# A change to a kernel

A Trainium2 kernel in raw Bass. Each change is traced through the code before it is run; then its result is given, and at the end why.

## The inputs

From the reference program:

~~~python
D_MODEL = 1024
BATCH = 1
SEQ = 512
DEPTH = 4
DEC_BATCH = 8
DEC_SEQ = 4
PAST_LEN = 256
PAGE_SIZE = 128
N_MIXERS = 3
N_HG_LAYERS = (DEPTH + 2) // 3
N_AT_LAYERS = (DEPTH + 1) // 3
N_RW_LAYERS = DEPTH // 3
HG_HEADS = 8
HG_DK = 128
HG_DV = D_MODEL // HG_HEADS
HG_FDIM = HG_HEADS * HG_DK
HG_CHUNK = 64
HG_F_MIN = 1e-30
AT_HEADS = 8
AT_HD = D_MODEL // AT_HEADS // 2
AT_QBLK = 128
SUBLN_EPS = 1e-5
RW_HEAD = 64
RW_HEADS = D_MODEL // RW_HEAD
RW_DECAY_LORA = 64
RW_AAA_LORA = 64
RW_GATE_LORA = 128
RW_GN_EPS = 64e-5
D_FF = 256 * ((8 * D_MODEL + 3 * 256 - 1) // (3 * 256))
RMS_EPS = 1e-6
kernel_name = 'hybrid_hgrn2_diffattn_rwkv7_decode_step'
~~~

The reference program's inputs, by name, type and shape:

~~~text
x_prompt: float32 [1, 512, 1024]
x_sample: float32 [8, 4, 1024]
cache_k: float32 [1, 20, 128, 8, 128]
cache_v: float32 [1, 20, 128, 8, 128]
page_table: int32 [8, 2]
state_hgrn: float32 [2, 8, 8, 128, 128]
state_rwkv: float32 [1, 8, 16, 64, 64]
state_shift: float32 [1, 8, 1024]
norm_mix: float32 [4, 1024]
norm_ffn: float32 [4, 1024]
final_norm: float32 [1024]
ffn_w_in: float32 [4, 1024, 5632]
ffn_w_out: float32 [4, 2816, 1024]
hg_w_in: float32 [2, 1024, 4096]
hg_lb_raw: float32 [4, 1024]
hg_norm: float32 [2, 1024]
hg_w_out: float32 [2, 1024, 1024]
at_w_in: float32 [1, 1024, 3072]
at_lam: float32 [1, 4, 64]
at_subln: float32 [1, 128]
at_w_out: float32 [1, 1024, 1024]
rw_mix: float32 [1, 6, 1024]
rw_w_rkv: float32 [1, 3, 1024, 1024]
rw_w0: float32 [1, 1024]
rw_w1: float32 [1, 1024, 64]
rw_w2: float32 [1, 64, 1024]
rw_a0: float32 [1, 1024]
rw_a1: float32 [1, 1024, 64]
rw_a2: float32 [1, 64, 1024]
rw_g1: float32 [1, 1024, 128]
rw_g2: float32 [1, 128, 1024]
rw_k_k: float32 [1, 1024]
rw_k_a: float32 [1, 1024]
rw_r_k: float32 [1, 16, 64]
rw_ln_w: float32 [1, 1024]
rw_ln_b: float32 [1, 1024]
rw_w_o: float32 [1, 1024, 1024]
~~~

## The kernel

This version passes the check below. Parts that the changes do not touch are left out, as marked.

~~~python
import math
from contextlib import ExitStack
import numpy as np
import concourse.bass as bass
from concourse import mybir
F32 = mybir.dt.float32
I32 = mybir.dt.int32
F32R = mybir.dt.float32r
ALU = mybir.AluOpType
ACT = mybir.ActivationFunctionType
AX = mybir.AxisListType
D = 1024
P = 128
KC = D // P
# ... lines 15 to 17 left out
NT = NP_TOK + NS_TOK
HALF = NT // 2
# ... lines 20 to 22 left out
FU = FC // 2
HU = 2 * FU + KC
SLOTS = 4
SLOT = FU * P
HEADS = 8
# ... lines 28 to 35 left out
HD = 64
# ... lines 37 to 153 left out
def build(nc, T, depth=DEPTH):
    UB = unit_bases(depth)
    with ExitStack() as ctx:
        def sb(name, shape, dt=F32):
            return ctx.enter_context(nc.sbuf_tensor(name, shape, dt))
        S = Semaphores(nc, ctx)
# ... lines 160 to 164 left out
        ring = sb("ring", [P, SLOTS * SLOT])
# ... lines 166 to 189 left out
        def acc(k):
            return PS[:, 2 * k:2 * k + 2, 0:HALF]
        def halves(ap):
            return ap.rearrange("p (a t) -> p a t", a=2)
# ... lines 194 to 196 left out
        cell = sb("cell", [P, 64])
        ar = Arena(arena_r, SPLIT)
        hh, hl = (ar.take(KC * NT) for _ in range(2))
        wh = [ar.take(SLOT) for _ in range(2)]
        wl = [ar.take(SLOT) for _ in range(2)]
        shared = ar.at
        wh3, wl3 = wh + [ar.take(D)], wl + [ar.take(D)]
# ... lines 204 to 247 left out
        c_nm, c_ls, c_rl = ([cell[:, o + 2 * n:o + 2 * n + 2] for n in range(2)] for o in (20, 24, 28))
        c_ssq, c_std, c_rs = (cell[:, o:o + 6] for o in (36, 42, 48))
        c_snm, c_sls, c_srl, c_sco = (cell[:, o:o + 2] for o in (54, 56, 58, 60))
# ... lines 251 to 257 stand in the diff
        rw_hwa, rw_hg = ar.take(NT), ar.take(NT)
        rw_sh = ar.take(KC * 9)
        rw_ls, rw_lg = ([ar.take(P) for _ in range(2)] for _ in range(2))
        rw_lw = rw_R[:, 4 * NT:4 * NT + KC * 256]
        MW = N2 * C2
        rw_p, rw_bc, rw_kn, rw_pp, rw_rn, rw_k2, rw_be, rw_pi = (
# ... lines 264 to 284 left out
        ar = Arena(ring, (out2 + 2) * SLOT)
        ar.take(out2 * SLOT)
        rw_st0, rw_st = ([ar.take(N2 * HD) for _ in range(2)] for _ in range(2))
        rw_sq = ar.take(NT)
# ... lines 289 to 296 stand in the diff
        SMP_MM = ("y", "xy", "hw", "u", "ut")
# ... lines 298 to 308 left out
        def upto(steps, step, h):
            return h * len(steps) + steps.index(step) + 1
# ... lines 311 to 313 left out
        def of_pair(area, h, t0=0, t1=NT):
            return area[:, h * NT + t0:h * NT + t1]
# ... lines 316 to 340 left out
        def _(sp):
            sp.dma_start(vec[:, :], T["vec"]).then_inc(S("x_in0"), 16)
            sp.dma_start(ring[:, 0:D], T["w_mix0"][0, :, :]).then_inc(S("slot_in0"), 16)
            for c in range(KC):
                cs = slice(c * NT, (c + 1) * NT)
                sp.dma_start(X[:, cs], T["x"][:, cs]).then_inc(S(("x_in0", "x_in1", "x_in2")[(c + 1) // 3]), 16)
                if c == 1:
                    sp.dma_start(ring[:, SLOT:SLOT + D], T["w_mix0"][1, :, :]).then_inc(S("slot_in1"), 16)
# ... lines 349 to 413 left out
            def rwkv_units(layer):
                src, base = T[f"w_mix{layer}"], UB[layer, "mix"]
                for n in range(3 * HEADS):
# ... lines 417 to 419 left out
                    sp.dma_start(ring[:, u % 4 * SLOT:u % 4 * SLOT + D], src[row, :, :]).then_inc(S(f"slot_in{u % 4}"), 16)
# ... lines 421 to 451 left out
        def _(pe):
# ... lines 453 to 489 left out
            def block_product(a, w, c, hi, lo, start, stop):
                ws = slice(c * P, (c + 1) * P)
                for n, (part, rhs) in enumerate(((wh3[w], hi), (wh3[w], lo), (wl3[w], hi))):
                    for hf in range(2):
                        o = c * NT + hf * HALF
                        mm = pe.matmul(PS[:, 2 * a + hf, 0:HALF], part[:, ws], rhs[:, o:o + HALF],
                                       start=start and n == 0, stop=stop and n == 2)
                return mm
# ... lines 498 to 535 left out
            def hgrn(layer):
# ... lines 537 to 539 left out
                def project(h, first, last, head0=False):
                    for n in range(first, last):
                        k, c = n // KC, n % KC
                        if c == 0:
                            pe.wait_ge(S(L + before[k]), h + 1)
                            pe.wait_ge(S(L + "wl"), h * 4 + (KC * j + k + 1))
                        if head0 and k == 0:
                            pe.wait_ge(S(L + "hl"), 2 * KC * j + c + 1)
# ... lines 548 to 625 left out
                def out_block(m, c):
                    if c == 0:
                        pe.wait_ge(S(L + "x"), m + KC * j + 1)
                        pe.wait_ge(S(L + "wl"), 4 * HEADS * (j + 1) + KC * j + m + 1)
                    if m == 0:
                        pe.wait_ge(S(L + "hl"), 2 * KC * j + KC + c + 1)
# ... lines 632 to 833 left out
            def rwkv(layer):
# ... lines 835 to 837 left out
                def unit_block(n, c):
                    k, h = n // HEADS, n % HEADS
                    if c == 0:
                        pe.wait_ge(S("rw_wl"), n + 1)
                        if n >= 2:
                            pe.wait_ge(S("rw_ev"), n - 1)
                    if h == 0 or n == 1:
                        pe.wait_ge(S("rw_hl"), KC * k + c + 1)
# ... lines 846 to 853 left out
                def over_tokens(a, w, src):
                    for hf in range(2):
                        mm = pe.matmul(PS[:, 2 * a + hf, 0:HALF], w, src[:, hf * HALF:(hf + 1) * HALF], start=True, stop=True)
                    return mm
# ... lines 858 to 881 left out
                def hidden_wa():
                    pe.wait_ge(S("rw_xm"), KC + 2)
                    pe.wait_ge(S("rw_lw_in"), 16)
                    for c in range(KC):
                        for hf in range(2):
                            o = c * NT + hf * HALF
                            pe.matmul(PS[0:HD, 4 + hf, 0:HALF], rw_lw[:, c * 256:c * 256 + HD], rw_K[:, o:o + HALF],
                                      start=c == 0, stop=c == KC - 1)
                            mm = pe.matmul(PS[HD:P, 4 + hf, 0:HALF], rw_lw[:, c * 256 + HD:c * 256 + P], rw_V[:, o:o + HALF],
                                           start=c == 0, stop=c == KC - 1)
                    mm.then_inc(S("rw_lora_mm"), 1)
                def hidden_g():
                    pe.wait_ge(S("rw_xm"), KC + 3)
                    for c in range(KC):
                        for hf in range(2):
                            o = c * NT + hf * HALF
                            mm = pe.matmul(PS[:, 6 + hf, 0:HALF], rw_lw[:, c * 256 + P:(c + 1) * 256], rw_K[:, o:o + HALF],
                                           start=c == 0, stop=c == KC - 1)
                    mm.then_inc(S("rw_lora_mm"), 1)
                def key_norm(n, a):
                    pe.wait_ge(S("rw_prep_ev"), upto(PREP_EV, "kn_sq", n))
                    if n:
                        pe.wait_ge(S("rw_masked"), upto(MASKED, "smp", n - 1))
                    over_tokens(a, blocks, rw_rn[n % 2]).then_inc(S("rw_prep_mm"), 1)
                def decay(n, a):
                    if n:
                        pe.wait_ge(S("rw_prep_ev"), upto(PREP_EV, "kn_rt", n))
                    else:
                        pe.wait_ge(S("rw_hidden"), 3)
                    pe.wait_ge(S(f"rw_ls_in{n % 2}"), 32 * (n // 2 + 1))
                    over_tokens(a, rw_ls[n % 2][0:HD, :], rw_hwa[0:HD, :]).then_inc(S("rw_prep_mm"), 1)
                def rate(n, a):
                    pe.wait_ge(S("rw_prep_ev"), upto(PREP_EV, "w", n))
                    over_tokens(a, rw_ls[n % 2][HD:P, :], rw_hwa[HD:P, :]).then_inc(S("rw_prep_mm"), 1)
                def bonus(n, a):
# ... lines 917 to 919 left out
                    over_tokens(a, blocks, of_pair(rw_K, n)).then_inc(S("rw_prep_mm"), 1)
                def matrix(n, k):
                    s = n % 2
                    if k == 0:
                        pe.wait_ge(S("rw_prep"), upto(PREP, "ops", n))
                        pe.wait_ge(S("rw_prep_ev"), upto(PREP_EV, "a", n))
                        if n >= 2:
                            pe.wait_ge(S("rw_gn_ev"), upto(GN_EV, "rt", n - 2))
# ... lines 928 to 931 left out
                    pairs = ((rw_be[s], rw_pp[s]), (rw_pp[s], rw_be[s]), (rw_k2[s], rw_pp[s]),
                             (rw_be[s], of_pair(rw_R, n)), (rw_k2[s], of_pair(rw_R, n)))
# ... lines 934 to 962 left out
                def sample_inverse(h):
                    s = h % 2
                    pe.wait_ge(S("rw_s_inv"), 2 * h + 1)
                    if h:
                        pe.wait_ge(S("rw_state"), h)
# ... lines 968 to 1014 left out
                def sample_state(h):
                    s = h % 2
                    pe.wait_ge(S("rw_vx"), h + 1)
                    pe.wait_ge(S("rw_st"), N2 * (h + 1))
                    pe.wait_ge(S("rw_op_ev"), h + 1)
                    for hd in rw_heads:
                        mm = pe.matmul(PS[hd, 5, :], rw_tms[s][hd, 2 * HD:3 * HD], rw_vx[s][hd, :], start=True, stop=True)
                    mm.then_inc(S("rw_dss_mm"), 1)
                def mean(g):
                    pe.wait_ge(S("rw_o_ev"), g + 1)
                    if g < HEADS - 1:
                        pe.wait_ge(S("rw_tm_ev"), upto(TM, "tms", g + 1))
# ... lines 1027 to 1039 stand in the diff
                    r = of_pair(rw_R, h)
                    def level(lv, *more_products):
# ... lines 1042 to 1049 left out
                    def level_2(lv):
# ... lines 1051 to 1053 left out
                        elif h:
                            pe.wait_ge(S("rw_o_ev"), h)
# ... lines 1056 to 1065 left out
                    if more:
                        key_norm(n, 0)
# ... lines 1068 to 1101 left out
                    if former:
# ... lines 1103 to 1127 left out
                    sample_turn(h)
                    pe.wait_ge(S("rw_st"), N2 * (h + 1))
# ... lines 1130 to 1155 stand in the diff
                    unit_block(0, c)
                    if c:
# ... lines 1158 to 1166 left out
                for step, a, n in ((key_norm, 2, 17), (decay, 3, 18), (rate, 2, 19), (bonus, 3, 20)):
# ... lines 1168 to 1171 left out
                pe.wait_ge(S("rw_ev"), 3 * HEADS)
                for k in range(6):
# ... lines 1174 to 1179 stand in the diff
                        out_block(m, c)
                out_block(0, KC - 1)
# ... lines 1182 to 1190 left out
        def _(act):
# ... lines 1192 to 1195 left out
            def root(name, a):
                act.wait_ge(S("norm_ssq"), nth(name) + 1)
                act.activation(halves(rstd[:, :]), acc(a), ACT.Sqrt, scale=1.0 / D, bias=scratch[:, 0:1])\
                   .then_inc(S("norm_rms"), 1)
            def folded_root(name):
                act.wait_ge(S("norm_ssq"), nth(name) + 1)
                act.activation(rstd[:, 0:NT // 4], PS[:, 0, 0:NT // 4], ACT.Sqrt, scale=1024.0 / D, bias=scratch[:, 1:2])\
                   .then_inc(S("norm_rms"), 1)
            def high(L, gain, src, dst, c):
                act.activation(dst[:, c * NT:(c + 1) * NT], src[:, c, :], ACT.Copy, scale=vec3[:, gain, c:c + 1])\
                   .then_inc(S(L + "hh"), 1)
            def done(ubase, i, k):
                act.wait_ge(S("unit_done"), i * 4 + (ubase + k + 1))
            def hg_split(layer, h, n):
# ... lines 1210 to 1212 left out
                act.activation(wh[n % 2][:, 0:D], ring[:, k * SLOT:k * SLOT + D], ACT.Copy).then_inc(S("hg_wh"), 1)
            def at_split(layer, h, n):
                u = UB[layer, "mix"] + n
                act.wait_ge(S(f"slot_in{u % 4}"), h * 16 + 16 * (u // 4 + 1))
                act.activation(wh3[n][:, 0:D], ring[:, u % 4 * SLOT:u % 4 * SLOT + D], ACT.Copy).then_inc(S("at_wh"), 1)
            def rw_split(layer, n):
                u = UB[layer, "mix"] + n
                act.wait_ge(S(f"slot_in{u % 4}"), 16 * (u // 4 + 1))
                act.activation(wh[n % 2][:, 0:D], ring[:, u % 4 * SLOT:u % 4 * SLOT + D], ACT.Copy).then_inc(S("rw_wh"), 1)
# ... lines 1222 to 1341 left out
            def attention(layer):
# ... lines 1343 to 1347 left out
                def out_split(m):
                    u = UB[layer, "out"] + m
                    act.wait_ge(S(f"slot_in{u % 4}"), 16 * (u // 4 + 1))
                    act.wait_ge(S(f"last_in{u % 4}"), 16 * (m // 4 + 1))
                    act.activation(wh[m % 2][:, 0:D], ring[:, u % 4 * SLOT:u % 4 * SLOT + D], ACT.Copy).then_inc(S("at_wh"), 1)
                def out_high(c):
                    act.activation(hh[:, c * NT:(c + 1) * NT], o3[:, c, :], ACT.Copy).then_inc(S("at_hh"), 1)
                def mix(h, more):
# ... lines 1356 to 1414 left out
                    act.activation(c_std, c_ssq, ACT.Sqrt, scale=1.0 / P, bias=c_sub).then_inc(S("at_std"), 1)
# ... lines 1416 to 1426 left out
                for m in range(KC):
                    act.wait_ge(S("unit_done"), UB[layer, "out"] + m + 1)
                    if m < KC - 2:
                        out_split(m + 2)
# ... lines 1431 to 1434 left out
            def rwkv(layer):
# ... lines 1436 to 1438 left out
                def high_part(src, c):
                    act.activation(hh[:, c * NT:(c + 1) * NT], of_pair(src, c), ACT.Copy).then_inc(S("rw_hh"), 1)
                def unit(n):
# ... lines 1442 to 1446 left out
                    act.activation(halves(of_pair((rw_R, rw_K, rw_V)[n // HEADS], n % HEADS)), acc(n % 2), ACT.Copy)\
                       .then_inc(S("rw_ev"), 1)
                def key_square(n):
                    act.wait_ge(S("rw_prep"), upto(PREP, "kn", n))
# ... lines 1451 to 1459 stand in the diff
                        act.wait_ge(S("rw_state"), n - 1)
                    act.activation(halves(rw_p[n % 2]), acc(a), ACT.Sigmoid, bias=vec3[:, V_W0, n:n + 1]).then_inc(S("rw_prep_ev"), 1)
                def rate(n, a):
                    act.wait_ge(S("rw_prep_mm"), upto(PREP_MM, "a", n))
                    act.activation(halves(rw_be[n % 2]), acc(a), ACT.Sigmoid, bias=vec3[:, V_A0, n:n + 1]).then_inc(S("rw_prep_ev"), 1)
                def exps(n):
                    s = n % 2
                    act.wait_ge(S("rw_prep"), upto(PREP, "bc", n))
                    act.activation(rw_p[s], rw_bc[s], ACT.Exp, scale=-KAPPA)
                    act.activation(rw_pi[s], rw_bc[s], ACT.Exp, scale=KAPPA)
                    act.activation(rw_pp[s], rw_pp[s], ACT.Exp, scale=-KAPPA).then_inc(S("rw_prep_ev"), 1)
# ... lines 1471 to 1494 left out
                def sample_hw(h):
# ... lines 1496 to 1499 left out
                    act.activation(both_sides(rw_wr[h % 2], 1), by_sample(of_pair(rw_R, h, NP_TOK, NT)), ACT.Copy)
# ... lines 1501 to 1509 left out
                def centre_square(g):
                    act.wait_ge(S("rw_oc"), g + 1)
                    act.wait_ge(S("rw_yb"), g)
# ... lines 1513 to 1522 stand in the diff
                    def state(c):
# ... lines 1524 to 1529 left out
                        key_square(n)
# ... lines 1531 to 1538 stand in the diff
                    if more:
                        decay(n, 0)
# ... lines 1541 to 1547 left out
                    if more:
                        exps(n)
                    act.wait_ge(S("rw_y_mm"), INV * h + INV)
                    act.activation(rw_hv[s], PS[:, 6, :], ACT.Copy)
                    if former:
                        gates(g)
                    level(h, 5)
                    if former:
                        centre_square(g)
                    act.wait_ge(S("rw_post_mm"), 2 * h + 1)
# ... lines 1558 to 1565 stand in the diff
                    for c in range(1, 5):
                        state(c)
# ... lines 1568 to 1575 left out
                    act.activation(in_order(of_pair(rw_R, h, 0, NP_TOK)), two_banks(4, 1), ACT.Copy).then_inc(S("rw_op_ev"), 1)
                    act.wait_ge(S("rw_o_mm"), h + 1)
                    act.activation(by_sample(of_pair(rw_R, h, NP_TOK, NT)), both_sides(PS[:, 7, 0:2 * NS_TOK], 1), ACT.Copy).then_inc(S("rw_o_ev"), 1)
                def out_split(m):
# ... lines 1580 to 1586 stand in the diff
                unit(0)
                unit(1)
# ... lines 1589 to 1591 left out
                act.activation(halves(rw_hwa[0:HD, :]), PS[0:HD, 4:6, 0:HALF], ACT.Tanh).then_inc(S("rw_hidden"), 1)
                act.activation(halves(rw_hwa[HD:P, :]), PS[HD:P, 4:6, 0:HALF], ACT.Copy).then_inc(S("rw_hidden"), 1)
                unit(4)
                act.activation(halves(rw_hg), acc(3), ACT.Sigmoid).then_inc(S("rw_hidden"), 1)
                for n in range(5, 2 * HEADS + 1):
                    if n % HEADS == HEADS - 1:
                        act.wait_ge(S("rw_xm"), KC + 3 + n // HEADS + 1)
                        for c in range(KC):
# ... lines 1600 to 1602 left out
                                act.wait_ge(S("unit_done"), base + n + 1)
                            high_part(rw_V, c)
# ... lines 1605 to 1611 stand in the diff
                rate(0, 2)
                exps(0)
                for n in range(20, 3 * HEADS):
                    unit(n)
                matrix(0)
# ... lines 1617 to 1641 stand in the diff
            for c in range(KC):
                if c < 2:
# ... lines 1644 to 1646 left out
                high("hg_", V_MIX, x3, hh, c)
# ... lines 1648 to 1655 left out
        def _(dve):
            def factor(name):
                dve.wait_ge(S("norm_rms"), nth(name) + 1)
                dve.reciprocal(rstd[:, :], rstd[:, :])
                dve.drain()
            def folded_factor(name):
                dve.wait_ge(S("norm_rms"), nth(name) + 1)
                dve.reciprocal(rstd[:, 0:NT // 4], rstd[:, 0:NT // 4]).then_inc(S("fin_r"), 1)
# ... lines 1664 to 1672 left out
            def low(L, count, gain, src, hi, lo, c):
                cs = slice(c * NT, (c + 1) * NT)
                dve.wait_ge(S(L + "hh"), count + c + 1)
                dve.scalar_tensor_tensor(lo[:, cs], src[:, c, :], vec3[:, gain, c:c + 1], hi[:, cs].bitcast(F32),
                                         ALU.mult, ALU.subtract).then_inc(S(L + "hl"), 1)
            def hg_rest(layer, h, n):
                k = (UB[layer, "mix"] + n) % 4
                dve.wait_ge(S("hg_wh"), h * 4 + (KC * (layer // 3) + n + 1))
                dve.tensor_tensor(wl[n % 2][:, 0:D], ring[:, k * SLOT:k * SLOT + D],
                                  wh[n % 2][:, 0:D].bitcast(F32), ALU.subtract).then_inc(S("hg_wl"), 1)
            def at_rest(layer, h, n):
                u = UB[layer, "mix"] + n
                dve.wait_ge(S("at_wh"), h * 3 + (n + 1))
                dve.tensor_tensor(wl3[n][:, 0:D], ring[:, u % 4 * SLOT:u % 4 * SLOT + D],
                                  wh3[n][:, 0:D].bitcast(F32), ALU.subtract).then_inc(S("at_wl"), 1)
            def rw_rest(layer, n):
                u = UB[layer, "mix"] + n
                dve.wait_ge(S("rw_wh"), n + 1)
                dve.tensor_tensor(wl[n % 2][:, 0:D], ring[:, u % 4 * SLOT:u % 4 * SLOT + D],
                                  wh[n % 2][:, 0:D].bitcast(F32), ALU.subtract).then_inc(S("rw_wl"), 1)
            def ff_rest(layer, i, n, width):
                k = (UB[layer, "ff"] + n) % 4
                dve.wait_ge(S("ff_wh"), i * 4 + (2 * HU * layer + n + 1))
                dve.tensor_tensor(wl[n % 2][:, 0:width], ring[:, k * SLOT:k * SLOT + width],
                                  wh[n % 2][:, 0:width].bitcast(F32), ALU.subtract).then_inc(S("ff_wl"), 1)
# ... lines 1698 to 1717 left out
            def feed_forward(layer):
                base = UB[layer, "ff"]
                for s in range(2):
# ... lines 1721 to 1751 left out
                    for m in range(KC):
                        dve.wait_ge(S("unit_done"), base + n0 + m + 1)
                        xm = halves(X[:, m * NT:(m + 1) * NT])
                        dve.tensor_tensor(xm, xm, acc(2 + m % 2), ALU.add).then_inc(S("ff_x"), 1)
# ... lines 1756 to 1759 left out
            def hgrn(layer):
# ... lines 1761 to 1786 left out
                def mix(h, more):
# ... lines 1788 to 1805 left out
                    for n in range(LEVELS):
# ... lines 1807 to 1810 left out
                        else:
# ... lines 1812 to 1825 left out
                            dve.tensor_tensor(kv[:, :, 0, :], kv[:, :, 0, :],
                                              dv[:, :, 1:2].to_broadcast([P, m, blk]), ALU.mult).then_inc(S(L + "lvl"), 1)
# ... lines 1828 to 1902 left out
            def add_rows(L, h, base, d, accs, layer=None):
                if layer is not None:
                    ff_rest(layer, 0, 0, D)
                for m in range(KC):
# ... lines 1907 to 1911 left out
                    dve.tensor_tensor(xm, xm, acc(accs[m % len(accs)]), ALU.add).then_inc(S(L + "x"), 1)
# ... lines 1913 to 1919 left out
            def attention(layer):
# ... lines 1921 to 1938 left out
                def key_evict(h, first=False):
# ... lines 1940 to 1942 left out
                    dve.tensor_tensor(halves(at_k), acc(1), halves(rstd[:, :]), ALU.mult).then_inc(S("at_ev_k"), 1)
# ... lines 1944 to 1952 left out
                def mix(h, more):
# ... lines 1954 to 1973 left out
                    def out_rest(m):
                        u = UB[layer, "out"] + m
                        dve.wait_ge(S("at_wh"), 3 * HEADS + m + 1)
                        dve.tensor_tensor(wl[m % 2][:, 0:D], ring[:, u % 4 * SLOT:u % 4 * SLOT + D],
                                          wh[m % 2][:, 0:D].bitcast(F32), ALU.subtract).then_inc(S("at_wl"), 1)
                    def out_low(c):
                        cs = slice(c * NT, (c + 1) * NT)
                        dve.wait_ge(S("at_hh"), KC + c + 1)
                        dve.tensor_tensor(hl[:, cs], O[:, cs], hh[:, cs].bitcast(F32), ALU.subtract).then_inc(S("at_hl"), 1)
# ... lines 1983 to 1994 left out
                    dve.tensor_tensor(halves(at_v), acc(0), halves(rstd[:, :]), ALU.mult).then_inc(S("at_ev_v"), 1)
# ... lines 1996 to 2038 left out
                    else:
                        out_low(KC - 1)
                        for m in range(KC):
# ... lines 2042 to 2047 left out
                            dve.tensor_tensor(xm, xm, acc(m % 4), ALU.add).then_inc(S("at_x"), 1)
# ... lines 2049 to 2058 left out
            def rwkv(layer):
# ... lines 2060 to 2064 left out
                def every(mask):
                    return mask.unsqueeze(1).to_broadcast([P, N2, C2])
# ... lines 2067 to 2071 left out
                def mixed(mix, dst, c):
                    return dve.scalar_tensor_tensor(of_pair(dst, c), o3[:, c, :], vec3[:, V_RWMIX + mix, c:c + 1], h3[:, c, :],
                                                    ALU.mult, ALU.add)
                def low_part(src, k, c):
                    cs = slice(c * NT, (c + 1) * NT)
                    dve.wait_ge(S("rw_hh"), KC * k + c + 1)
# ... lines 2078 to 2090 stand in the diff
                    dve.tensor_tensor_scan(rw_bc[s], const("reset"), rw_p[s], 0.0, ALU.mult, ALU.add)
                    dve.drain()
                    dve.tensor_tensor(rw_pp[s], rw_bc[s], rw_p[s], ALU.subtract).then_inc(S("rw_prep"), 1)
                def rates(n):
                    s = n % 2
# ... lines 2096 to 2101 stand in the diff
                    dve.tensor_tensor(rw_be[s], rw_be[s], rw_kn[s], ALU.mult)
                    dve.drain()
                    dve.scalar_tensor_tensor(k, of_pair(rw_R, n), gain(V_RK, n), rw_k2[s], ALU.mult, ALU.mult)\
                       .then_inc(S("rw_prep"), 1)
                def operands(n):
                    s = n % 2
                    r = of_pair(rw_R, n)
                    dve.drain()
                    dve.wait_ge(S("rw_prep_ev"), upto(PREP_EV, "exps", n))
# ... lines 2111 to 2114 left out
                def bonus(n, a):
                    dve.wait_ge(S("rw_prep_mm"), upto(PREP_MM, "bonus", n))
                    dve.tensor_tensor(halves(of_pair(rw_K, n)), acc(a), halves(of_pair(rw_V, n)), ALU.mult).then_inc(S("rw_prep"), 1)
# ... lines 2118 to 2120 left out
                def ends(n):
# ... lines 2122 to 2124 left out
                    for dst, src in ((rw_bc[s], rw_k2[s]), (rw_kn[s], rw_be[s])):
                        dve.tensor_tensor(chunks(dst[:, 0:NP_TOK], N2, C2), chunks(src[:, 0:NP_TOK], N2, C2),
                                          pc.to_broadcast([P, N2, C2]), ALU.mult)
                        last = dve.tensor_tensor(chunks(dst[:, NP_TOK:NT], NB, TB), chunks(src[:, NP_TOK:NT], NB, TB),
                                                 pcs.to_broadcast([P, NB, TB]), ALU.mult)
# ... lines 2130 to 2175 left out
                def spread(dst, src):
                    return dve.tensor_tensor(dst.rearrange("p (b v) -> p b v", b=NB), src.unsqueeze(1).to_broadcast([P, NB, HD]),
                                             const("bmask2").unsqueeze(2).to_broadcast([P, NB, HD]), ALU.mult)
                def sample_state(h):
                    s = h % 2
                    st3 = rw_st0[s].rearrange("p (b v) -> p b v", b=NB)
                    dve.wait_ge(S("rw_dss_mm"), h + 1)
                    dve.tensor_tensor(st3, st3, chunk_ends(h)[1].to_broadcast([P, NB, HD]), ALU.mult)
                    dve.drain()
                    dve.tensor_tensor(rw_st0[s], rw_st0[s], PS[:, 5, :], ALU.add).then_inc(S("rw_state"), 1)
                def centred(g):
                    o = halves(of_pair(rw_R, g))
                    dve.wait_ge(S("rw_gn_mm"), upto(GN_MM, "mu", g))
# ... lines 2189 to 2204 stand in the diff
                    more, former = n < HEADS, g >= 0
                    if more:
# ... lines 2207 to 2210 left out
                    sample_masked(h)
# ... lines 2212 to 2225 stand in the diff
                        decays(n)
                    if former:
# ... lines 2228 to 2232 left out
                    dve.tensor_tensor(mat(rw_at[s]), eye, pc.to_broadcast([P, N2, C2]), ALU.mult)
# ... lines 2234 to 2238 left out
                    r = in_order(of_pair(rw_R, h, 0, NP_TOK))
# ... lines 2240 to 2242 left out
                    if former:
                        normed(g)
# ... lines 2245 to 2248 left out
                    elif former:
                        gated(g)
                    dve.wait_ge(S("rw_smp_ev"), upto(SMP_EV, "ut", h))
                    spread(rw_vx[s], rw_tms[s][:, 0:HD]).then_inc(S("rw_vx"), 1)
# ... lines 2253 to 2260 stand in the diff
                def normed_input(c):
# ... lines 2262 to 2264 left out
                for c in range(KC):
# ... lines 2266 to 2268 left out
                    dve.tensor_tensor(o3[:, c, 1:NP_TOK], h3[:, c, 0:NP_TOK - 1], h3[:, c, 1:NP_TOK], ALU.subtract)
# ... lines 2270 to 2272 left out
                    dve.tensor_tensor(os_[:, :, 1:TB], hs[:, :, 0:TB - 1], hs[:, :, 1:TB], ALU.subtract)
                    dve.tensor_tensor(os_[:, :, 0], vec3[:, V_SHIFT:V_SHIFT + NB, c], hs[:, :, 0], ALU.subtract)
                    if c:
                        low_part(rw_K, 0, c - 1)
                    dve.drain()
                    mixed(0, rw_K, c).then_inc(S("rw_xm"), 1)
                low_part(rw_K, 0, KC - 1)
# ... lines 2280 to 2290 left out
                mix_all(4, rw_V)
# ... lines 2292 to 2295 left out
                mix_all(1, rw_V)
# ... lines 2297 to 2300 left out
                for c in range(KC):
                    low_part(rw_V, 1, c)
                rw_rest(layer, 9)
                mix_all(2, rw_V)
# ... lines 2305 to 2307 left out
                for c in range(KC):
                    low_part(rw_V, 2, c)
# ... lines 2310 to 2317 stand in the diff
                rates(0)
# ... lines 2319 to 2331 left out
                masked(0, "rbt", rw_zkt, 2, 0, "strict")
# ... lines 2333 to 2352 stand in the diff
                    dve.tensor_tensor(xm, xm, acc((0, 3, 1, 2)[m % 4]), ALU.add).then_inc(S("rw_x"), 1)
                    after_mixer(layer, m)
                dve.wait_ge(S("rw_sh_out"), 16)
            def lower_bounds():
# ... lines 2357 to 2363 left out
                dve.tensor_tensor(lbs[:, :].rearrange("p (l c) -> p l c", l=4), raw.rearrange("p (l c) -> p l c", l=4),
                                  mx.unsqueeze(1).to_broadcast([P, 4, KC]), ALU.subtract).then_inc(S("col_dve"), 1)
# ... lines 2366 to 2371 left out
                dve.reciprocal(rs, sm)
                dve.drain()
                dve.tensor_tensor(lbs[:, :].rearrange("p (l c) -> p l c", l=4), lbs[:, :].rearrange("p (l c) -> p l c", l=4),
                                  rs.unsqueeze(1).to_broadcast([P, 4, KC]), ALU.mult)
# ... lines 2376 to 2400 left out
        def _(pool):
# ... lines 2402 to 2444 left out
            def rwkv(layer):
# ... lines 2446 to 2451 left out
                def gate_weights(h):
                    pool.dma_start(rw_lg[h % 2], T["rw_g2"][h, :, :]).then_inc(S(f"rw_lg_in{h % 2}"), 16)
                def states(h):
                    pool.dma_start(rw_st0[h % 2], T["rw_s0"][h, :, :]).then_inc(S(f"rw_s0_in{h % 2}"), 16)
                for h in range(2):
                    hidden_weights(h)
# ... lines 2458 to 2470 stand in the diff
                    pool.wait_ge(S("rw_st_out"), 32 * (h + 1))
                    pool.sem_inc(S("rw_st_free"), 1)
# ... lines 2473 to 2480 stand in the diff
                    pool.wait_ge(S("ff_x"), 2 * KC * layer + CREDITS["ff_x"])
# ... lines 2482 to 2566 left out
~~~

## The check

Each version is built for the chip and then run in the instruction-level simulator with its race detector on. The run must end, and the outputs must be finite and agree with the reference within bounds. A version can fail by a data race, a semaphore race, a deadlock, NaN or inf, wrong values, a read of memory that it has not written, or a refusal by the build. The simulator fills memory that was never written with NaN and refuses most reads of bytes that still belong to an earlier tile.

## Change 1, to the kernel above

~~~diff
--- before.py
+++ after.py
@@ -251,7 +251,7 @@
         c_slope, c_gain, c_sign, c_nlam = cell[:, 10:11], cell[:, 11:12], cell[:, 12:13], cell[:, 13:14]
         c_w0a0, c_w0, c_a0 = cell[:, 32:34], cell[:, 32:33], cell[:, 33:34]
         c_lam, c_sub, c_gn = cell[:, 14:18], cell[:, 18:19], cell[:, 19:20]
-        c_table = cell[:, 62:63]
+        c_table, c_half = cell[:, 62:63], cell[:, 63:64]
         ar = Arena(arena_t, ARENA)
         ar.take(shared)
         rw_R, rw_K, rw_V = (ar.take(KC * NT) for _ in range(3))
@@ -289,8 +289,10 @@
         PREP = ("kn", "bc", "rk", "ops", "bonus", "ends")
         PREP_MM = ("kn", "w", "a", "bonus")
         PREP_EV = ("kn_sq", "kn_rt", "w", "a", "exps")
-        GN_MM = ("mu", "var")
-        GN_EV = ("sq", "rt")
+        KEY_POW = [1, 2] + [2 * n - 1 for n in range(2, HEADS)]
+        NORM_POW = [2 * g + 4 for g in range(HEADS - 2)] + [2 * HEADS - 1, 2 * HEADS]
+        GN_MM = ("mu", "g", "var")
+        GN_EV = ("g", "sq", "rt")
         MAT = ("mt", "m", "zkt", "rbt", "rkt", "smp")
         MASKED = ("x", "zkt", "rbt", "rkt", "smp")
         TM = ("v", "z", "kp", "bp", "tms")
@@ -1027,13 +1029,12 @@
                     over_tokens(1, blocks, of_pair(rw_R, g)).then_inc(S("rw_gn_mm"), 1)
                 def variance(g, a):
                     pe.wait_ge(S("rw_gn_ev"), upto(GN_EV, "sq", g))
-                    pe.wait_ge(S("rw_g_ev"), g + 1)
                     over_tokens(a, blocks, rw_sq).then_inc(S("rw_gn_mm"), 1)
                 def gates(g):
                     if g + 2 < HEADS:
                         pe.wait_ge(S("rw_prep_ev"), upto(PREP_EV, "a", g + 2))
                     pe.wait_ge(S(f"rw_lg_in{g % 2}"), 16 * (g // 2 + 1))
-                    over_tokens(0, rw_lg[g % 2], rw_hg).then_inc(S("rw_g_mm"), 1)
+                    over_tokens(0, rw_lg[g % 2], rw_hg).then_inc(S("rw_gn_mm"), 1)
                 def pair(h):
                     s, n, g = h % 2, h + 1, h - 1
                     more, former = n < HEADS, g >= 0
@@ -1130,26 +1131,21 @@
                     prompt_out(N2 - 1).then_inc(S("rw_op_mm"), 1)
                     if more:
                         matrix(n, 4)
-                    else:
-                        pe.wait_ge(S("rw_gn_ev"), upto(GN_EV, "rt", g))
-                        gates(h)
                     sample_out(h)
                     if more:
                         matrix(n, 5)
-                    else:
-                        mean(h)
                     sample_state(h)
                 def out_block(m, c):
                     if c == 0:
                         if m < 4:
-                            pe.wait_ge(S(("rw_g_ev", "rw_o_ev", "rw_gn_ev", "rw_state")[m]),
-                                       (HEADS, HEADS, upto(GN_EV, "rt", HEADS - 1), HEADS)[m])
+                            pe.wait_ge(S(("rw_gn_ev", "rw_o_ev", "rw_gn_ev", "rw_state")[m]),
+                                       (upto(GN_EV, "g", HEADS - 1), HEADS, upto(GN_EV, "rt", HEADS - 1), HEADS)[m])
                         else:
                             pe.wait_ge(S("rw_x"), m + 1)
                         pe.wait_ge(S("rw_wl"), 3 * HEADS + m + 1)
                     if m < 2:
                         pe.wait_ge(S("rw_hl"), 3 * KC + c + 1)
-                    mm = block_product((0, 3, 1, 2)[m % 4], m % 3, c, hh, hl, c == 0, c == KC - 1)
+                    mm = block_product((0, 3, 1, 2)[m % 4], m % 2, c, hh, hl, c == 0, c == KC - 1)
                     if c == KC - 1:
                         mm.then_inc(S("unit_done"), 1)
                 for c in range(KC):
@@ -1174,6 +1170,8 @@
                     matrix(0, k)
                 for h in range(HEADS):
                     pair(h)
+                mean(HEADS - 1)
+                gates(HEADS - 1)
                 variance(HEADS - 1, 1)
                 for m in range(2):
                     for c in range(KC - 1):
@@ -1451,9 +1449,6 @@
                     if n >= 2:
                         act.wait_ge(S("rw_dss_mm"), n - 1)
                     act.activation(rw_rn[n % 2], rw_kn[n % 2], ACT.Square).then_inc(S("rw_prep_ev"), 1)
-                def key_root(n, a):
-                    act.wait_ge(S("rw_prep_mm"), upto(PREP_MM, "kn", n))
-                    act.activation(halves(rw_rn[n % 2]), acc(a), ACT.Sqrt).then_inc(S("rw_prep_ev"), 1)
                 def decay(n, a):
                     act.wait_ge(S("rw_prep_mm"), upto(PREP_MM, "w", n))
                     if n >= 2:
@@ -1513,10 +1508,10 @@
                     act.activation(rw_sq, of_pair(rw_R, g), ACT.Square).then_inc(S("rw_gn_ev"), 1)
                 def variance_root(g, a):
                     act.wait_ge(S("rw_gn_mm"), upto(GN_MM, "var", g))
-                    act.activation(halves(rw_sq), acc(a), ACT.Sqrt, scale=1.0 / HD, bias=c_gn).then_inc(S("rw_gn_ev"), 1)
+                    act.activation(halves(rw_sq), acc(a), ACT.Identity, scale=1.0 / HD, bias=c_gn).then_inc(S("rw_gn_ev"), 1)
                 def gates(g):
-                    act.wait_ge(S("rw_g_mm"), g + 1)
-                    act.activation(halves(of_pair(rw_V, g)), acc(0), ACT.Copy).then_inc(S("rw_g_ev"), 1)
+                    act.wait_ge(S("rw_gn_mm"), upto(GN_MM, "g", g))
+                    act.activation(halves(of_pair(rw_V, g)), acc(0), ACT.Copy).then_inc(S("rw_gn_ev"), 1)
                 def pair(h):
                     s, n, g = h % 2, h + 1, h - 1
                     more, former = n < HEADS, g >= 0
@@ -1531,8 +1526,6 @@
                     turned(h, 0)
                     turned(h, 1)
                     level(h, 1)
-                    if more:
-                        key_root(n, 0)
                     turned(h, 2)
                     turned(h, 3)
                     level(h, 2)
@@ -1558,8 +1551,6 @@
                     act.activation(rw_nu, PS[:, 6, :], ACT.Copy).then_inc(S("rw_post_ev"), 1)
                     act.wait_ge(S("rw_post_mm"), 2 * h + 2)
                     act.activation(rw_w[s], PS[:, 7, :], ACT.Copy).then_inc(S("rw_post_ev"), 1)
-                    if former:
-                        act.activation(c_table, c_gn, ACT.Sqrt)
                     state(0)
                     if former:
                         variance_root(g, 0)
@@ -1580,7 +1571,7 @@
                     u = UB[layer, "out"] + m
                     act.wait_ge(S(f"slot_in{u % 4}"), 16 * (u // 4 + 1))
                     act.wait_ge(S(f"last_in{u % 4}"), 16 * ((LAYER_RW - LAYER_AT) * (KC // 4) + m // 4 + 1))
-                    act.activation(wh3[m % 3][:, 0:D], ring[:, u % 4 * SLOT:u % 4 * SLOT + D], ACT.Copy).then_inc(S("rw_wh"), 1)
+                    act.activation(wh[m % 2][:, 0:D], ring[:, u % 4 * SLOT:u % 4 * SLOT + D], ACT.Copy).then_inc(S("rw_wh"), 1)
                 for c in range(KC):
                     act.wait_ge(S("rw_xm"), c + 1)
                     high_part(rw_K, c)
@@ -1605,7 +1596,6 @@
                     unit(n)
                 key_square(0)
                 unit(17)
-                key_root(0, 2)
                 unit(18)
                 decay(0, 3)
                 unit(19)
@@ -1617,25 +1607,23 @@
                 for h in range(HEADS):
                     pair(h)
                 last = HEADS - 1
-                gates(last)
-                centre_square(last)
                 act.wait_ge(S("rw_dss_mm"), HEADS)
                 out_split(0)
                 high_part(rw_R, 0)
+                gates(last)
+                centre_square(last)
                 high_part(rw_R, 1)
                 variance_root(last, 1)
                 for c in range(2, KC - 1):
                     high_part(rw_R, c)
                 out_split(1)
-                act.wait_ge(S("rw_hl"), 3 * KC + 4)
-                out_split(2)
                 act.wait_ge(S("rw_yb"), HEADS)
                 high_part(rw_R, KC - 1)
                 for m in range(KC):
                     act.wait_ge(S("unit_done"), UB[layer, "out"] + m + 1)
-                    if m < KC - 3:
-                        out_split(m + 3)
-                    elif m >= KC - 2:
+                    if m < KC - 2:
+                        out_split(m + 2)
+                    else:
                         ff_split(layer, 0, m - (KC - 2), D)
                     after_mixer(layer, m)
                     square(norm_name(layer, "f"), x3, m)
@@ -2078,13 +2066,9 @@
                     dve.tensor_tensor(hl[:, cs], of_pair(src, c), hh[:, cs].bitcast(F32), ALU.subtract).then_inc(S("rw_hl"), 1)
                 def keys(n):
                     dve.tensor_scalar(rw_kn[n % 2], of_pair(rw_K, n), gain(V_KK, n), None, ALU.mult).then_inc(S("rw_prep"), 1)
-                def key_norm(n, hf):
-                    rn = rw_rn[n % 2][:, hf * HALF:(hf + 1) * HALF]
-                    if hf == 0:
-                        dve.wait_ge(S("rw_prep_ev"), upto(PREP_EV, "kn_rt", n))
-                        dve.tensor_scalar(rw_rn[n % 2], rw_rn[n % 2], 1e-12, None, ALU.max)
-                        dve.drain()
-                    dve.reciprocal(rn, rn)
+                def key_norm(n, a):
+                    dve.wait_ge(S("rw_prep_mm"), upto(PREP_MM, "kn", n))
+                    dve.tensor_scalar(halves(rw_rn[n % 2]), acc(a), 1e-24, None, ALU.max).then_inc(S("rw_prep_ev"), 1)
                 def decays(n):
                     s = n % 2
                     dve.wait_ge(S("rw_prep_ev"), upto(PREP_EV, "w", n))
@@ -2096,6 +2080,7 @@
                     k = of_pair(rw_K, n)
                     dve.wait_ge(S("rw_prep_ev"), upto(PREP_EV, "a", n))
                     dve.tensor_scalar(rw_k2[s], rw_be[s], -1.0, gain(V_KA, n), ALU.add, ALU.mult)
+                    dve.wait_ge(S("rw_pow"), KEY_POW[n])
                     dve.tensor_tensor(rw_kn[s], rw_kn[s], rw_rn[s], ALU.mult)
                     dve.drain()
                     dve.scalar_tensor_tensor(rw_k2[s], rw_k2[s], 1.0, k, ALU.add, ALU.mult)
@@ -2189,16 +2174,14 @@
                     dve.scalar_tensor_tensor(o, acc(1), -1.0 / HD, o, ALU.mult, ALU.add).then_inc(S("rw_oc"), 1)
                 def normed(g):
                     o = of_pair(rw_R, g)
-                    dve.wait_ge(S("rw_gn_ev"), upto(GN_EV, "rt", g))
-                    dve.reciprocal(rw_sq, rw_sq)
-                    dve.drain()
+                    dve.wait_ge(S("rw_pow"), NORM_POW[g])
                     dve.scalar_tensor_tensor(o, o, gain(V_LNW, g), rw_sq, ALU.mult, ALU.mult)
                 def gated(g):
                     o = of_pair(rw_R, g)
                     dve.drain()
                     dve.scalar_tensor_tensor(o, o, gain(V_LNB, g), of_pair(rw_K, g), ALU.add, ALU.add)
                     dve.drain()
-                    dve.wait_ge(S("rw_g_ev"), g + 1)
+                    dve.wait_ge(S("rw_gn_ev"), upto(GN_EV, "g", g))
                     dve.tensor_tensor(o, o, of_pair(rw_V, g), ALU.mult).then_inc(S("rw_yb"), 1)
                 def pair(h):
                     s, n, g = h % 2, h + 1, h - 1
@@ -2212,14 +2195,12 @@
                     if former:
                         sample_state(g)
                     level(h, 2)
+                    if more:
+                        key_norm(n, 0)
                     sample_first_level(h)
-                    if more:
-                        key_norm(n, 0)
                     level(h, 3)
                     if g >= 1:
                         gated(g - 1)
-                    if more:
-                        key_norm(n, 1)
                     sample_second_level(h)
                     level(h, 4)
                     if more:
@@ -2253,8 +2234,8 @@
                 def out_rest(m):
                     u = UB[layer, "out"] + m
                     dve.wait_ge(S("rw_wh"), 3 * HEADS + m + 1)
-                    dve.tensor_tensor(wl3[m % 3][:, 0:D], ring[:, u % 4 * SLOT:u % 4 * SLOT + D],
-                                      wh3[m % 3][:, 0:D].bitcast(F32), ALU.subtract).then_inc(S("rw_wl"), 1)
+                    dve.tensor_tensor(wl[m % 2][:, 0:D], ring[:, u % 4 * SLOT:u % 4 * SLOT + D],
+                                      wh[m % 2][:, 0:D].bitcast(F32), ALU.subtract).then_inc(S("rw_wl"), 1)
                 dve.memset(c_gn, GN_EPS)
                 folded_factor(norm_name(layer, "m"))
                 rw_rest(layer, 1)
@@ -2310,8 +2291,7 @@
                 rw_rest(layer, 17)
                 keys(0)
                 rw_rest(layer, 18)
-                key_norm(0, 0)
-                key_norm(0, 1)
+                key_norm(0, 2)
                 rw_rest(layer, 19)
                 decays(0)
                 rw_rest(layer, 20)
@@ -2333,20 +2313,21 @@
                 for h in range(HEADS):
                     pair(h)
                 last = HEADS - 1
+                sample_state(last)
                 centred(last)
-                sample_state(last)
                 out_rest(0)
-                for c in range(KC - 1):
+                for c in range(2):
+                    low_part(rw_R, 3, c)
+                normed(last)
+                gated(last)
+                for c in range(2, KC - 1):
                     low_part(rw_R, 3, c)
                 out_rest(1)
-                normed(last)
-                gated(last)
                 low_part(rw_R, 3, KC - 1)
-                out_rest(2)
                 for m in range(KC):
-                    if m < KC - 3:
-                        out_rest(m + 3)
-                    elif m >= KC - 2:
+                    if m < KC - 2:
+                        out_rest(m + 2)
+                    else:
                         ff_rest(layer, 0, m - (KC - 2), D)
                     dve.wait_ge(S("unit_done"), UB[layer, "out"] + m + 1)
                     xm = halves(X[:, m * NT:(m + 1) * NT])
@@ -2458,13 +2439,27 @@
                     gate_weights(h)
                 pool.wait_ge(S("rw_shift"), 1)
                 pool.dma_start(T["sh_out"], rw_sh).then_inc(S("rw_sh_out"), 16)
+                pool.memset(c_half, -0.5)
+                pool.drain()
+                pool.wait_ge(S("rw_prep_ev"), upto(PREP_EV, "kn_rt", 0))
+                pool.tensor_tensor(rw_rn[0], rw_rn[0], c_half.to_broadcast([P, NT]), ALU.pow).then_inc(S("rw_pow"), 1)
                 pool.wait_ge(S("unit_done"), base + 3 * HEADS)
                 for h in range(2):
                     states(h)
+                def key_power(n):
+                    pool.wait_ge(S("rw_prep_ev"), upto(PREP_EV, "kn_rt", n))
+                    pool.tensor_tensor(rw_rn[n % 2], rw_rn[n % 2], c_half.to_broadcast([P, NT]), ALU.pow).then_inc(S("rw_pow"), 1)
+                def norm_power(g):
+                    pool.wait_ge(S("rw_gn_ev"), upto(GN_EV, "rt", g))
+                    pool.tensor_tensor(rw_sq, rw_sq, c_half.to_broadcast([P, NT]), ALU.pow).then_inc(S("rw_pow"), 1)
                 for h in range(HEADS):
                     if h + 2 < HEADS:
                         pool.wait_ge(S("rw_prep_mm"), upto(PREP_MM, "a", h))
                         hidden_weights(h + 2)
+                    if h + 1 < HEADS:
+                        key_power(h + 1)
+                    if h:
+                        norm_power(h - 1)
                     pool.wait_ge(S("rw_state"), h + 1)
                     pool.dma_start(T["rw_so"][h, :, :], rw_st0[h % 2]).then_inc(S("rw_st_out"), 16)
                     pool.dma_start(T["rw_po"][h, :, :], rw_st[h % 2][:, (N2 - 1) * HD:N2 * HD]).then_inc(S("rw_st_out"), 16)
@@ -2473,8 +2468,9 @@
                     if h + 2 < HEADS:
                         states(h + 2)
                     if 1 <= h < HEADS - 1:
-                        pool.wait_ge(S("rw_g_mm"), h)
+                        pool.wait_ge(S("rw_gn_mm"), upto(GN_MM, "g", h - 1))
                         gate_weights(h + 1)
+                norm_power(HEADS - 1)
                 pool.wait_ge(S("rw_sh_out"), 16)
             for layer in range(depth):
                 if layer == 1:
~~~

### Trace

1. Hunks, in order.
- `c_half = cell[:, 63:64]`: a new name in a [P, 64] cell.
- Tables: `KEY_POW` and `NORM_POW` are new. `GN_MM` becomes mu, g, var and `GN_EV` becomes g, sq, rt.
- PE: `variance` drops its gate wait. `gates` increments `rw_gn_mm`. The last pair's `gates` and `mean` move after the loop. `out_block` waits on `rw_gn_ev` and uses weight slots `m % 2`.
- ACT: `key_root` and the table warmer are removed. `variance_root` becomes Identity. The gate copy increments `rw_gn_ev`. The tail is reordered and uses two weight slots.
- DVE: `key_norm` now evicts the PSUM accumulator with a max and increments `rw_prep_ev`. `rates` and `normed` wait on `rw_pow`. The tail is reordered.
- Pool: memset of `c_half`, in-place powers of `rw_rn` and `rw_sq`, and gate-weight waits on `rw_gn_mm`.

2. Do the `rw_pow` constants match Pool's order? Pool issues key 0 (1) and key 1 at h=0 (2). At h=1 it issues key 2 (3) and norm 0 (4). At h=6 it issues key 7 (13) and norm 5 (14). At h=7 comes norm 6 (15), and after the loop norm 7 (16). `KEY_POW` gives 1, 2, 3, 5, ..., 13. `NORM_POW` gives 4, 6, ..., 14, 15, 16. Both agree.

3. Do the powers have the right operands? `pool.memset(c_half, -0.5)` is followed by `pool.drain()` before the first use, and column 63 is in range. The operands are SBUF areas, so the Trainium skill's ban on Pool touching PSUM (page "PSUM — Partial Sum Buffer") is respected. The skill does not say whether Pool has a `pow`. The arithmetic is right: max(sum, 1e-24)^-0.5 replaces 1/max(root, 1e-12), and (var + eps)^-0.5 replaces the reciprocal root.

4. Can Pool's order block? At iteration h, `key_power(h + 1)` needs the key norm of pair h. `norm_power(h - 1)` needs that pair's variance eviction. Then `rw_state` >= h+1 is met early in DVE's pair h+1, before that pair's `rates`. The gate-weight wait at the end of iteration h asks for g of h-1, which PE issues in pair h. No cycle appears in the printed lines.

5. Is `rw_gn_ev` still a single ordered stream? ACT makes all three increments: `gates(g)`, then `centre_square(g)`, then `variance_root(g, 0)`, which is the order g, sq, rt. In the tail the order is the same. `variance` waits for 3g+2, so the old gate wait is contained in it. On PE the tail is `mean`, `gates`, `variance`, matching `GN_MM`. PE's order inside `pair` lies in omitted lines.

6. Does moving `gates(7)` lose protection of acc(0), banks 0 and 1? The removed wait was for rt of g=6. Now `mean(7)` comes first and waits `rw_o_ev` >= 8. ACT makes that increment at the end of pair 7, after `variance_root(6, 0)`. The bank is free. `variance(7, 1)` reuses acc(1) only after sq of 7, which follows `centred`. Output block 0 waits for g of 7 and block 2 for rt of 7, so both are covered.

7. Tail data: `high_part(rw_R, 0)` now precedes `centre_square(7)`, whose wait is `rw_yb` >= 7. ACT already passed `rw_yb` >= 6 in `centre_square(6)`, so heads 0 and 1 are finished. Heads 2 to 6 follow `centre_square(7)`, and head 7 waits `rw_yb` >= 8. With two weight slots, `out_split(m + 2)` follows `unit_done` for m, and DVE's rest waits `rw_wh` for the same m+2. These close.

8. Now `rw_prep_ev`. Its counts are kn_sq 5n+1, kn_rt 5n+2, w 5n+3, a 5n+4, exps 5n+5. Formerly all came from ACT in queue order. Now kn_rt comes from DVE: `dve.tensor_scalar(halves(rw_rn[n % 2]), acc(a), 1e-24, ...).then_inc(S("rw_prep_ev"), 1)`. Does anything order kn_rt before w on ACT?

9. For n >= 1, PE's `decay` runs `pe.wait_ge(S("rw_prep_ev"), upto(PREP_EV, "kn_rt", n))`, and ACT's `decay` waits for that product. So w follows kn_rt. With n=1, value 7 can only be five earlier increments, kn_sq(1) and kn_rt(1), since kn_rt(1) follows kn_sq(1) through PE's product. Ordered.

10. For n=0 PE takes the other branch: `pe.wait_ge(S("rw_hidden"), 3)`, then `rw_ls_in0` >= 32, then the product increments `rw_prep_mm` to 2. Neither wait mentions DVE's key norm. ACT runs `key_square(0)`, `unit(17)`, `unit(18)`, `decay(0, 3)`. The removed `key_root(0, 2)` stood between units 17 and 18 and supplied the order through ACT's own queue. ACT's `decay(0, 3)` waits only for `rw_prep_mm` >= 2 before its Sigmoid increments `rw_prep_ev`.

11. Could units 17 or 18 supply the order instead? PE's unit 18 needs `rw_wl` >= 19, from `rw_rest(layer, 18)`. DVE issues `rw_rest(18)` and then `key_norm(0, 2)`, so that wait proves only work before the key norm. `rw_rest(19)` is behind it and serves unit 19. The loop pairs decay with 18; its body is partly omitted, so the exact placement around unit 18 is unseen, but neither placement requires `rw_rest(19)`. The banks differ too: the key norm uses acc(2), decay acc(3).

12. Follow the values. After `key_square(0)`, `rw_prep_ev` = 1. PE issues the key-norm product (`rw_prep_mm` 1) and later the decay product (2). If DVE is late, ACT's Sigmoid raises `rw_prep_ev` to 2. Pool waits `upto(PREP_EV, "kn_rt", 0)` = 2 and passes, then takes the power of `rw_rn[0]` while DVE has not written, or is writing, the clamped sum there. If DVE is in time, its increment meets the wait. Two increments on different engines can therefore satisfy the same wait. DVE's `decays(0)` waits for 3 and PE's `rate(0)` likewise, so those need both increments and remain sound; only Pool's first wait is ambiguous.

13. Forecast: one place fails, the kn_rt wait for pair 0, where DVE's key norm and ACT's decay both increment `rw_prep_ev` unordered. On likely timing DVE wins and values stay right, but the ordering is absent on every schedule, so the race detector should report a semaphore race; the overlap on `rw_rn[0]` is its consequence. The remaining doubt is the omitted PE loop lines, which could hold another wait.

Verdict before the run: it fails with a semaphore race (chance of passing: 14 in 100).

### Result

The version failed with a semaphore race.

~~~text
SemaphoreRace: Activation (I-18515) increments semaphore 183:rw_prep_ev from 2 to 3 and is not ordered after Pool (I-24045)'s wait for it >= 2, which can be met by DVE (I-21710) (incremented it to 2) and also by this update: on hardware the wait may pass after either.
~~~

## Trying a fix

Step 10 found it: Activation I-18515 is the Sigmoid of `decay(0, 3)`, DVE I-21710 is `key_norm(0, 2)`, Pool I-24045 waits for `rw_prep_ev` >= 2. One repair is to order the Sigmoid after DVE's increment; PE's `decay` already does so for n >= 1.

~~~diff
--- before.py
+++ after.py
@@ -907,7 +907,6 @@
                     over_tokens(a, blocks, rw_rn[n % 2]).then_inc(S("rw_prep_mm"), 1)
                 def decay(n, a):
-                    if n:
-                        pe.wait_ge(S("rw_prep_ev"), upto(PREP_EV, "kn_rt", n))
-                    else:
+                    pe.wait_ge(S("rw_prep_ev"), upto(PREP_EV, "kn_rt", n))
+                    if n == 0:
                         pe.wait_ge(S("rw_hidden"), 3)
                     pe.wait_ge(S(f"rw_ls_in{n % 2}"), 32 * (n // 2 + 1))
~~~

The Sigmoid waits for PE's decay product, which now follows both counted increments, so only `kn_sq` and `kn_rt` can meet Pool's wait. DVE's `key_norm(0, 2)` needs PE's earlier key-norm product and `rw_rest(layer, 18)`, neither of which needs the decay product, so a deadlock is unlikely. No count changes. The remaining risk is a second fault in the rearranged pairs or tail, partly in left-out lines. Chance of passing: 82 in 100.

The patched version passed the check.

The pass confirms that ordering pair 0's decay product after the key norm removes the race. The patch cures the fault: `decay` now waits for the key norm in every pair, and pair 0 keeps its `rw_hidden` wait besides. It gives up any overlap of pair 0's decay product with DVE's eviction. That `rw_rest(layer, 18)` does not need that product rests partly on left-out lines. The patched version was not run on a chip. No hunk of change 1 was tested alone.

## Why change 1 failed

The rule is the race detector's: where every increment adds 1, as on `rw_prep_ev`, an increment that a wait for at least a count did not count must be ordered after that wait, or after the increments that it counted. Before the change, ACT's queue supplied the second order. A chip could be harmed: had ACT come first, Pool could have raised `rw_rn[0]` to the power before DVE's clamped sum landed.

The trace in hindsight. The forecast was right. Step 10 decided it, by finding that PE's n=0 branch has no link to DVE's key norm; step 12 then got the values. The run took the order that step 13 thought likely, with DVE first.

The recounts of steps 2, 8 and 9 hold: `rw_pow` runs from 1 to 16, and kn_rt stands at 5n+2, hence 2 and 7.

Steps 4, 5 and 11 rested partly on left-out PE or DVE lines. The failing run settles step 13's doubt that a hidden wait might order the pair. The patched version keeps Pool's `ALU.pow` and passes, so step 3's open point is settled for the build and the simulator, not for a chip.

To carry over. When one increment in a counted sequence moves to another engine, check for each wait value, the first trip's special branch included, that every increment which the wait does not count, be it the moved one or a later one, is ordered after that wait or after the increments that it counts.
